# A change to a kernel

A Trainium2 kernel in raw Bass. Each change is traced through the code before it is run; then its result is given, and at the end why.

## The inputs

From the reference program:

~~~python
D_MODEL = 1024
BATCH = 1
SEQ = 256
DEPTH = 1
F32 = jnp.float32
EPS = 1e-6
PLE_DIM = 256
A_HEADS = 8
A_HEAD_DIM = 64
A_WIDTH = A_HEADS * A_HEAD_DIM
MOBA_BLOCK = 256
MOBA_TOPK = 3
MOBA_QCHUNK = 16
SSD_D_INNER = D_MODEL
SSD_HEAD_DIM = 64
SSD_HEADS = SSD_D_INNER // SSD_HEAD_DIM
SSD_GROUPS = 2
SSD_D_STATE = 128
SSD_CONV = 4
SSD_CHUNK = 256
SSD_CONV_DIM = SSD_D_INNER + 2 * SSD_GROUPS * SSD_D_STATE
MOE_GROUPS = 4
MOE_EXPERTS_PER_GROUP = 4
MOE_EXPERTS = MOE_GROUPS * MOE_EXPERTS_PER_GROUP
MOE_TOPK = 2
MOE_D_FF = 512
OFF_Q = 0
OFF_K = OFF_Q + A_WIDTH
OFF_V = OFF_K + A_WIDTH
OFF_Z = OFF_V + A_WIDTH
OFF_XBC = OFF_Z + SSD_D_INNER
OFF_DT = OFF_XBC + SSD_CONV_DIM
OFF_GA = OFF_DT + SSD_HEADS
OFF_GB = OFF_GA + D_MODEL
IN_DIM = OFF_GB + D_MODEL
HEAD_DIM = 64
QBLOCK = 128
EPS_2 = 1e-5
SWA_HEADS = 8
SWA_KV_HEADS = 2
SWA_WINDOW = 128
DIFF_HEADS = 4
NSA_HEADS = 8
NSA_KV_HEADS = 2
CMP_BLOCK = 32
CMP_STRIDE = 16
CMP_HIDDEN = 256
SEL_BLOCK = 64
SEL_TOPN = 16
def setup_inputs(seed=0):
    out = dict(first_inputs(seed))
    for name, value in second_inputs(seed + 1).items():
        if name != "x":
            out[name + "_2"] = value
    return out
def setup_inputs(seed=0):
    import zlib
    import numpy as np
    out = dict(_drawn_inputs(seed))
    spreads = {}
    factors = {'d_skip': 3.87,
     'ssd_norm_g': 2.725,
     'b_rg': 64.0,
     'b_re': 7.096,
     'b_in_2': 4.597,
     'sinks_2': 6.363,
     'diff_lambda_2': 5.271,
     'diff_subln_g_2': 2.838,
     'cmp_pos_2': 8.0,
     'cmp_b1_2': 40.077,
     'cmp_b2_2': 31.769,
     'router_b_2': 5.079,
     'exp_b1_2': 8.0,
     'exp_b2_2': 8.0,
     'ffn_norm_g': 3.987}
    for name, (base, spread) in spreads.items():
        noise = np.random.default_rng([zlib.crc32(name.encode()), seed]).standard_normal(out[name].shape)
        drawn = base * np.exp(spread * noise) if base else spread * noise
        out[name] = jnp.asarray(drawn.astype(out[name].dtype))
    for name, factor in factors.items():
        out[name] = (out[name] * factor).astype(out[name].dtype)
    return out
~~~

## The kernel

This version passes the check below. Parts that the changes do not touch are left out, as marked.

~~~python
from contextlib import ExitStack
import numpy as np
P = 128
T = 256
NT = T // P
D = 1024
KD = D // P
RING = 6
PASS = 4
SLOT = 4096
BIG = 1e30
R_BIG = 12484
# ... lines 13 to 16 left out
def build(nc, a):
# ... lines 18 to 25 left out
    NE1, NE2 = 16, 32
    ctx = ExitStack()
    with ctx:
        sems = {}
        def sem(name):
            if name not in sems:
                sems[name] = ctx.enter_context(nc.semaphore(name))
            return sems[name]
        def sb(name, cols, dt=F32, parts=P):
            return ctx.enter_context(nc.sbuf_tensor(name, [parts, cols], dt))[:, :]
        ring = sb("ring", RING * SLOT)
        X = sb("x_resid", NT * D).rearrange("p (t n) -> p t n", t=NT)
# ... lines 38 to 43 stand in the diff
        PT = r_at.rearrange("p (b m q) -> p b m q", b=2, m=8)
        AT = r_at.rearrange("p (k t) -> p k t", k=KD)
        ident = sb("ident", P)
        DM = sb("dist_causal", 512).rearrange("p (t k) -> p t k", t=2)
        DMW = sb("dist_window", 512).rearrange("p (t k) -> p t k", t=2)
        r_u = sb("r_u", 2048)
# ... lines 50 to 55 left out
        iota = sb("iota", P)
        io32 = iota[:, 0:32]
        ones = sb("ones", 256)
        VT = sb("vec_T", P)
# ... lines 60 to 65 stand in the diff
        lamv = sb("lambda_b", 256)
        sub_g = sb("subln_b", P)
        cb2 = sb("cmp_b2_b", 64)
# ... lines 69 to 71 left out
        wr1 = r_wr1[:, 0:KD * 20].rearrange("p (k n) -> p k n", k=KD)
# ... lines 73 to 81 left out
        sizes = sb("sizes", 34, mybir.dt.int32)
        r_big = sb("r_big", R_BIG)
# ... lines 84 to 110 left out
        HID = take(2048).rearrange("p (b n) -> p b n", b=2)
        GS = take(1024)
        SG = take(1024)
        US = take(1024)
        ACC = take(2048).rearrange("p (t n) -> p t n", t=2)
        b1q = r_big[:, 0:1024].rearrange("p (b n) -> p b n", b=2)
        HIDT = r_big[:, 1024:3072].rearrange("p (b n) -> p b n", b=2)
        HIDF = HID.rearrange("p b n -> p (b n)")
        HTF = HIDT.rearrange("p b n -> p (b n)")
        GSG = r_big[:, 7168:9216]
        lgT = r_big[:, 2048:2304]
        pick = r_big[:, 3072:3584].rearrange("p (b t s) -> p b t s", b=2, t=NT)
        tri = r_big[:, 3072:3584].rearrange("p (t k) -> p t k", t=NT)
        pickT = r_big[:, 3584:3840]
        YS = r_at[:, 0:1024]
        XG = r_at[:, 1024:2048].rearrange("p (k s) -> p k s", k=KD)
# ... lines 127 to 156 left out
        G12 = sb("mod_gates", 2048).rearrange("p (g n) -> p g n", g=2)
        mod_sum = G12[:, 1].rearrange("p (b n) -> p b n", b=2)
# ... lines 159 to 165 stand in the diff
            return w[r0:r0 + nk * P, c0:c0 + n].rearrange("(t p) n -> p t n", p=P)
        items, item_at = [], {}
# ... lines 168 to 172 left out
        for m, (nm, c0) in zip(mods_early[0:6], (("k", W1["k"]), ("v", W1["v"]), ("z0", W1["z"]), ("z1", W1["z"] + 512),
                                                 ("x0", W1["xbc"]), ("x1", W1["xbc"] + 512))):
# ... lines 175 to 203 left out
        for nm, c0, n in (("qa", W2["qa"], 512), ("kva", W2["kva"], 256), ("qb", W2["qb"], 512), ("kb", W2["kb"], 512),
                          ("vb", W2["vb"], 512), ("qc", W2["qc"], 512), ("kvc", W2["kvc"], 256),
                          ("kvs", W2["kvc"] + 256, 256), ("kvw", W2["kvw"], 256)):
# ... lines 207 to 235 left out
        n_s1 = len(seq)
# ... lines 237 to 255 left out
        base_pd2 = len(seq) + 3 * n1_exp
        PD = sem("products_done")
        pair_free = [sem("pair0_free"), sem("pair1_free")]
        gate_free, up_free = sem("gate_psum_free"), sem("up_psum_free")
        slot_loaded = [sem(f"slot{i}_loaded") for i in range(RING)]
        def pair(name):
            return ps[steps[name] % 2]
# ... lines 263 to 267 left out
        def add_maps(kind, tag, w=64):
# ... lines 269 to 300 left out
        def fill_range(c, part):
            at = 4 * (c - n_att1 - 1) + 2 * part
# ... lines 303 to 327 left out
        in_grp = rt_s[:, 194:202].rearrange("p (t n) -> p t n", t=NT)
# ... lines 329 to 335 stand in the diff
        def size_of(eng, e):
# ... lines 337 to 346 stand in the diff
                    with eng.If(size == c):
                        body(w)
        def smallest_first(eng, size, body):
            with eng.If(size == 0):
                body(H4)
            with eng.Else():
                with eng.If(size == 1):
                    body(H2)
                with eng.Else():
                    with eng.If(size == 2):
                        body(P)
                    with eng.Else():
                        body(T)
        @block.sync
        def _(sp):
            loads = {}
            def load(dst, src, s="vectors_loaded"):
                loads[s] = loads.get(s, 0) + 1
                sp.dma_start(dst, src).then_inc(sem(s), 16)
            def ring_load(j, ap, nk, n, wait):
                if wait is not None:
                    sp.wait_ge(PD, wait)
# ... lines 369 to 391 left out
            load(vr2[0:32, :], a["cmp_pos_2"][0].rearrange("j (l r) d -> (j l) (r d)", r=2))
            load(vr2[32:40, :], a["c_2"][0].rearrange("(r n) -> r n", n=P))
            for j in range(RING):
# ... lines 395 to 402 stand in the diff
            for half in range(2):
                load(cb2T[64 * half:64 * half + 64, :], a["cmp_b2_2"][0, 0].rearrange("(n o) -> n o", o=1), "small_loaded")
            for dst, src in ((dtb, a["dt_bias"][0]), (alog, a["a_log"][0]), (dsk, a["d_skip"][0]),
# ... lines 406 to 420 left out
            wd = a["w_down"][0].rearrange("e f d -> (e f) d")
# ... lines 422 to 428 stand in the diff
            def pair1(i, wait_of):
                for k in range(6):
                    expert1((j + k) % RING, k % 3, 2 * i + k // 3, wait_of(k))
# ... lines 432 to 436 left out
            sp.wait_ge(sem("h2_ready"), 1)
# ... lines 438 to 455 left out
            def expert2(slot, part, e, wait):
                sp.wait_ge(PD, wait)
                if part < 4:
                    src, nk = w1e[bass.ds(e * D + 2 * P * part, 2 * P), :], 2
                else:
                    src, nk = w2e[bass.ds(e * D + 512 * (part - 4), 512), :], 4
                dst = ring[:, slot * SLOT:(slot + 1) * SLOT].rearrange("p (t n) -> p t n", t=nk)
                sp.dma_start(dst, src.rearrange("(t p) n -> p t n", p=P)).then_inc(slot_loaded[slot], 16)
            j = base_exp2
            b1e = a["exp_b1_2"][0].rearrange("e (q n) -> (e q) n", q=4)
            def pair2(i, wait_of, first=False):
                for k in range(12):
                    if k % 6 == 0 and not first:
                        sp.wait_ge(PD, wait_of(k))
                        sp.dma_start(b1q[0:97:32, k // 6], b1e[bass.ds(8 * i + 4 * (k // 6), 4), :])\
                            .then_inc(sem(f"b1_loaded{k // 6}"), 16)
                    expert2((j + k) % RING, k % 6, 2 * i + k // 6, wait_of(k))
# ... lines 473 to 482 left out
            def link(ins):
                cnt[0] += 1
                ins.then_inc(sem("pool_step"), 1)
                pool.wait_ge(sem("pool_step"), cnt[0])
# ... lines 487 to 516 left out
        def _(act):
            s = nc.scalar
            cnt = {}
            def link(ins, name="act_step"):
                cnt[name] = cnt.get(name, 0) + 1
                ins.then_inc(sem(name), 1)
                act.wait_ge(sem(name), cnt[name])
            def products(name):
                act.wait_ge(PD, done_value(name))
            def freed(ins, name):
                ins.then_inc(pair_free[steps[name] % 2], 1)
                act.wait_ge(pair_free[steps[name] % 2], steps[name] // 2 + 1)
# ... lines 529 to 542 left out
            def attention(c0, c1):
                for c in range(c0, c1):
# ... lines 545 to 557 left out
                    rows = 15 if kind == "cmp" else P
# ... lines 559 to 562 left out
            def table(func):
# ... lines 564 to 587 left out
            act.wait_ge(sem("small_loaded"), 16 * n_small)
# ... lines 589 to 607 left out
            act.wait_ge(PD, done_value("wo1"))
# ... lines 609 to 617 left out
            def rows_of(b, e):
                got = ps[b - 1].rearrange("p (k s) -> p k s", k=KD)
                def body(w):
                    n = min(w, P)
                    act.wait_ge(sem(f"gathered{b}"), e + 1)
                    s.copy(XG[:, :, 0:n], got[:, :, 0:n]).then_inc(sem(f"xg_ready{b}"), 1)
                return body
            def turned(b, half, e, w):
                act.wait_ge(sem(f"hidden_turned{b}"), b * e + (half + 1))
                s.copy(HIDT[:, half, 0:4 * w], ps[2 - b][:, 0:4 * w]).then_inc(sem(f"hiddenT_ready{b}"), 1)
            def hidden_T2(e, w):
                act.wait_ge(sem("hidden_turned2"), e + 1)
                n = min(8 * w, 1024)
                ins = s.copy(HTF[:, 0:n], ps[0][:, 0:n])
# ... lines 632 to 659 stand in the diff
                products(f"pg{h}")
# ... lines 661 to 670 left out
            for nm, dst in (("ka", ka), ("ksl", ksl), ("kwn", kwn)):
                products(nm)
                src = pair(nm)[:, 0:256]
# ... lines 674 to 739 left out
            act.dma_start(YS[0:32, :], a["exp_b2_2"][0]).then_inc(sem("b2_loaded"), 16)
# ... lines 741 to 748 left out
            with looped(act, 0, NE2) as e:
                size = size_of(act, e)
                def body(w):
                    rows, n = (H2, 512) if w == H4 else (P, 512) if w == H2 else (P, 1024)
                    if w == T:
                        act.wait_ge(sem("up_times_gate"), e + 1)
                        ins = s.activation(GSG, GSG, ACT.Sigmoid, scale=1.702)
                    else:
                        act.wait_ge(sem("gate_limited"), e + 1)
                        ins = s.activation(SG[0:rows, 0:n], GS[0:rows, 0:n], ACT.Sigmoid, scale=1.702)
# ... lines 759 to 765 stand in the diff
            rms(X, 1, "rms_ready", scr=XN[:, 0])
        @block.vector
        def _(dve):
            v = nc.vector
            cnt = {}
            def link(ins, name="dve_step"):
                cnt[name] = cnt.get(name, 0) + 1
                ins.then_inc(sem(name), 1)
                dve.wait_ge(sem(name), cnt[name])
            def flag(name):
                cnt[name] = cnt.get(name, 0) + 1
                dve.sem_inc(sem(name), 1)
            def products(name):
                dve.wait_ge(PD, done_value(name))
            def freed(ins, name):
                ins.then_inc(pair_free[steps[name] % 2], 1)
                dve.wait_ge(pair_free[steps[name] % 2], steps[name] // 2 + 1)
# ... lines 783 to 791 left out
            def scaled_T(names, scale, shift, ready):
                for h in range(2):
                    products(names[h])
                    for k in range(4):
                        kk = 4 * h + k
                        src = pair(names[h])[:, 256 * k:256 * k + 256]
                        if shift is None:
                            ins = v.tensor_scalar(XT[:, kk], src, scale[:, kk:kk + 1], None, ALU.mult)
                        else:
                            ins = v.tensor_scalar(XT[:, kk], src, scale[:, kk:kk + 1], shift[:, kk:kk + 1], ALU.mult,
                                                  ALU.add)
                        if k < 3:
                            link(ins)
                    freed(ins, names[h])
                flag(ready)
# ... lines 807 to 836 left out
            def outputs(c):
# ... lines 838 to 916 left out
            dve.wait_ge(sem("small_loaded"), 16 * n_small)
# ... lines 918 to 996 left out
            for h in range(2):
# ... lines 998 to 1001 left out
                if h == 0:
# ... lines 1003 to 1008 stand in the diff
                link(v.memset(comb0[:, :, 0:1], before_all))
# ... lines 1010 to 1013 left out
            link(v.tensor_tensor(out=stackI, in0=ident[:, 0:32], in1=ident[:, 32:64], op=ALU.add))
# ... lines 1015 to 1027 stand in the diff
                products(part)
                freed(v.tensor_copy(lgT, pair(part)[:, 0:256]), part)
# ... lines 1030 to 1039 left out
            def ranks(n, step_name):
                link(v.tensor_scalar(sel_off[:, :, 0:n], sel[:, :, 0:n], 2.0 * T, -(2.0 * T + 1.0), ALU.mult, ALU.add))
# ... lines 1042 to 1053 stand in the diff
            logit_rows("rp1", "rt1")
            freed(v.tensor_tensor(out=lg1, in0=pair("rt1")[:, 0:40].rearrange("p (t n) -> p t n", t=NT),
                                  in1=over(rb1.unsqueeze(1), [P, NT, 20]), op=ALU.add), "rt1")
# ... lines 1057 to 1076 left out
            def weights1():
                dve.wait_ge(sem("route_exped"), 1)
# ... lines 1079 to 1082 left out
                link(v.reciprocal(w0, total))
                link(v.tensor_tensor(out=w1, in0=w0, in1=exps1[:, :, 4], op=ALU.mult))
# ... lines 1085 to 1092 stand in the diff
            def start_experts(b):
                picks(b, 0, 0)
# ... lines 1095 to 1097 left out
                dve.sem_inc(sem(f"ys_ready{b}"), 1)
# ... lines 1099 to 1109 left out
            dve.sem_inc(sem("pickT_ready1"), 1)
            dve.sem_inc(sem("sg_free"), 1)
# ... lines 1112 to 1130 stand in the diff
            for h in range(2):
                products(f"pp{h}")
# ... lines 1133 to 1138 left out
            dve.wait_ge(sem("p_loaded"), 16 * n_p)
# ... lines 1140 to 1153 left out
            for j in range(2):
                for h in range(2):
                    for r in range(2):
                        src = kraw[64 * h:64 * h + 64, j]
# ... lines 1158 to 1178 left out
            def merge2(b, h):
                products(f"y{b}{h}")
                gate = gates2[b, h]
# ... lines 1182 to 1207 left out
            for b in (2, 1):
                for h in range(2):
# ... lines 1210 to 1220 stand in the diff
                freed(v.tensor_tensor(out=halves(MRG, h), in0=two(f"no{h}"), in1=g1, op=ALU.mult), f"no{h}")
                link(v.tensor_tensor(out=halves(X, h), in0=halves(X, h), in1=halves(MRG, h), op=ALU.add))
# ... lines 1223 to 1245 left out
            dve.sem_inc(sem("outputs_added2"), 1)
            def hidden2(e, w):
                dve.wait_ge(PD, 6 * e + (base_pd2 + 4))
                if w == T:
# ... lines 1250 to 1254 left out
                    gate, up, sig, out = GSG, HIDF, GSG, HIDF
                else:
                    rows, n = (H2, 512) if w == H4 else (P, 512) if w == H2 else (P, 1024)
                    gate, up, sig, out = [x[0:rows, 0:n] for x in (GS, US, SG, HIDF)]
                    g_in, u_in = {H4: (ps[0][0:H2, 0:512], ps[0][H2:P, 0:512]), H2: (ps[0][:, 0:512], ps[0][:, 512:1024]),
                                  P: (ps[0], ps[1])}[w]
                    v.tensor_scalar(gate, g_in, 7.0, None, ALU.min).then_inc(sem("gate_limited"), 1)
# ... lines 1262 to 1269 left out
                v.tensor_tensor(out=out, in0=up, in1=sig, op=ALU.mult).then_inc(sem("hidden_ready2"), 1)
            def outputs_of_all(e):
                dve.wait_ge(PD, 6 * e + (base_pd2 + 6))
# ... lines 1273 to 1277 left out
                v.memset(YS, 0.0).then_inc(sem("ys_ready2"), 1)
            with looped(dve, 0, NE2 // 2) as i:
                for k in range(2):
                    e = 2 * i + k
                    dve.wait_ge(PD, 6 * e + (base_pd2 + 1))
                    picks(2, e + 1, 1 - k)
                    def body(w):
                        hidden2(e, w)
                        dve.wait_ge(sem("hidden_ready2"), e + 1)
                        add_outputs(2, e, ACC)
                        if w == T:
                            dve.wait_ge(sem("outputs_added2"), e + 2)
                            outputs_of_all(e)
# ... lines 1291 to 1294 left out
            dve.wait_ge(sem("outputs_added2"), NE2 + 2)
# ... lines 1296 to 1302 left out
        def _(pe):
# ... lines 1304 to 1312 left out
            def slot(j, nk, n=None):
                pe.wait_ge(slot_loaded[j % RING], uses_before(j))
# ... lines 1315 to 1318 left out
            def lin_T(name, w, xT, nct, nk=KD, c0=0, bias=None):
# ... lines 1320 to 1328 left out
                ins.then_inc(PD, 1)
            def lin_N(name, w, xT, n, nk=KD, c0=0, bias=None):
# ... lines 1331 to 1338 left out
                ins.then_inc(PD, 1)
            def transposes(name, src, k0, n=4):
# ... lines 1341 to 1348 stand in the diff
            def fill(c, part):
# ... lines 1350 to 1367 left out
            def attention(c0, c1):
# ... lines 1369 to 1379 left out
                for c in range(c0, c1):
# ... lines 1381 to 1385 left out
                    rows = 15 if cmp else P
# ... lines 1387 to 1408 left out
            pe.wait_ge(sem("vectors_loaded"), 16 * n_vec)
# ... lines 1410 to 1412 left out
            nc.tensor.transpose(ps[0][:, P:P + 40], vr[0:40, P:2 * P], ident[0:40, 0:40]).then_inc(PD, 1)
# ... lines 1414 to 1436 left out
            pe.wait_ge(sem("small_loaded"), 16 * n_small)
# ... lines 1438 to 1445 left out
            ins.then_inc(PD, 1)
            for k in range(4):
# ... lines 1448 to 1451 left out
                ins.then_inc(PD, 1)
# ... lines 1453 to 1457 left out
            mm(o[:, 16:32], U[:, 1, P:T], da[:, 16:32], start=False, stop=True).then_inc(PD, 1)
            def cum_rows(g):
# ... lines 1460 to 1465 left out
                ins.then_inc(PD, 1)
# ... lines 1467 to 1502 left out
                pe.wait_ge(pair_free[steps[f"mt{h}"] % 2], steps[f"mt{h}"] // 2 + 1)
# ... lines 1504 to 1511 stand in the diff
                for k in range(KD):
                    q = 32 * (k % 4)
                    ins = mm(o[q:q + 32, 0:256], rows[k], XT[:, k], start=(k < 4), stop=(k >= 4))
                ins.then_inc(PD, 1)
            def logits_back(name, turn, n):
# ... lines 1517 to 1520 left out
                ins.then_inc(PD, 1)
            def rows_back(name, t):
# ... lines 1523 to 1525 left out
                ins.then_inc(PD, 1)
            def ranks(n, step_name, turn):
# ... lines 1528 to 1531 left out
                mm(o[:, n:2 * n], tri[:, 1, P:T], sel[:, 1, 0:n], start=True, stop=True).then_inc(PD, 1)
            logits("rp1", [r_wr1[:, 20 * k:20 * k + 32] for k in range(KD)])
            rows_back("hb0", 0)
            logits_back("rt1", 1, 20)
# ... lines 1536 to 1574 stand in the diff
                                for t in range(w // P):
# ... lines 1576 to 1582 stand in the diff
                    return [(ps[0][H4 * q:H4 * q + H4, 0:512], x32, q, H4) for q in range(4)]
                if w == H2:
                    return [(ps[0][H2 * (q % 2):H2 * (q % 2) + H2, 512 * (q // 2):512 * (q // 2) + 512], x64, q, H2)
# ... lines 1586 to 1589 left out
            def up_of_all(e, buf):
# ... lines 1591 to 1593 left out
                pe.sem_inc(sem("whole_expert_begun"), 1)
# ... lines 1595 to 1603 left out
                ins.then_inc(PD, 4)
            def up_slot(j, n, i, size, e, buf):
                pe.wait_ge(slot_loaded[(j + n) % RING], value_of(j + n, i, 6))
                w_ = ring[:, ((j + n) % RING) * SLOT:((j + n) % RING + 1) * SLOT].rearrange("p (t n) -> p t n", t=2)
                def body(w):
                    if w == T:
                        up_of_all(e, buf)
                    else:
# ... lines 1612 to 1636 left out
                        ins.then_inc(PD, 1)
# ... lines 1638 to 1640 left out
            def turn_hidden2(e, size):
                def body(w):
                    if w == T:
                        pe.wait_ge(sem("xg_ready2"), e + 2)
                        for c in range(2 * KD):
                            ins = nc.tensor.transpose(pairs[:, P * c:P * c + P], HIDF[:, P * c:P * c + P], ident)
                    elif w == H4:
                        for c in range(4):
                            ins = nc.tensor.transpose(ps[0][:, H2 * c:H2 * c + H2], HIDF[0:H2, P * c:P * c + P],
                                                      ident[0:H2, 0:H2])
                    else:
                        for c in range(8 * w // P):
                            ins = nc.tensor.transpose(ps[0][:, P * c:P * c + P], HIDF[:, P * c:P * c + P], ident)
                    ins.then_inc(sem("hidden_turned2"), 1)
                in_turn(pe, size, body)
            def down_of_all():
# ... lines 1657 to 1662 left out
                pe.drain().then_inc(PD, 2)
            def down_slot(j, half, i, size):
                pe.wait_ge(slot_loaded[(j + half) % RING], value_of(j + half, i, 6))
                w_ = ring[:, ((j + half) % RING) * SLOT:((j + half) % RING + 1) * SLOT].rearrange("p (t n) -> p t n", t=4)
                def body(w):
                    if w == T:
                        down_of_all()
                        return
                    if w == P:
                        with nc.Fori(0, 2, engines=[pe.engine]) as o_:
                            for f in range(3):
                                at = P * (4 * half + f)
                                mm(pairs[:, bass.ds(o_ * 512 + 2048, 512)], HTF[:, at:at + P],
                                   W2_all[:, bass.ds(o_ * 512 + D * (4 * half + f), 512)],
                                   start=(half == 0 and f == 0), stop=False)
                        at = P * (4 * half + 3)
                        for o_ in range(2):
                            ins = mm(ps[2][:, 512 * o_:512 * o_ + 512], HTF[:, at:at + P],
                                     w_[:, 3, 512 * o_:512 * o_ + 512], start=False, stop=(half == 1))
                        ins.then_inc(PD, 1)
                        return
                    for o_ in range(2):
                        for f in range(4):
                            per = w // H4
                            x = f // per
                            at = 2 * w * f + w * half
                            ins = mm(ps[2][w * x:w * x + w, 512 * o_:512 * o_ + 512], HTF[:, at:at + w],
                                     w_[:, f, 512 * o_:512 * o_ + 512], start=(half == 0 and f % per == 0),
                                     stop=(half == 1 and (f + 1) % per == 0))
                    ins.then_inc(PD, 1)
                in_turn(pe, size, body, (H4, H2, P, T) if half else (H4, H2, P))
            def gather1(e, buf):
# ... lines 1695 to 1699 left out
                ins.then_inc(sem("gathered1"), 1)
# ... lines 1701 to 1707 left out
            def scatter1(e, size):
                pe.wait_ge(sem("ys_ready1"), e + 1)
                def body(w):
                    if w == T:
                        pe.drain().then_inc(sem("scattered1"), 1)
# ... lines 1713 to 1724 stand in the diff
                for t in range(NT):
                    for h in range(2):
# ... lines 1727 to 1755 stand in the diff
                gather1(e + 1, 1 - buf)
# ... lines 1757 to 1763 stand in the diff
                pe.wait_ge(sem("xg_ready2"), e + 1)
                for n in range(4):
                    up_slot(j, n, i, size, e, buf)
# ... lines 1767 to 1770 left out
                turn_hidden2(e, size)
                pe.wait_ge(sem("outputs_added2"), e + 2)
                pe.wait_ge(sem("hiddenT_ready2"), e + 1)
# ... lines 1774 to 1780 stand in the diff
                    i, par = divmod(e, PASS)
                    expert1(i, par, j0 + 3 * par, e, size_of(pe, e), size_of(pe, e - 1))
                pe.wait_ge(sem("pickT_ready1"), n + 1)
# ... lines 1784 to 1795 left out
            pe.wait_ge(sem("p_loaded"), 16 * n_p)
# ... lines 1797 to 1802 left out
            for i in mods_late:
# ... lines 1804 to 1813 left out
                ins.then_inc(PD, 1)
# ... lines 1815 to 1841 left out
            ins.then_inc(PD, 1)
# ... lines 1843 to 1864 left out
            def gate(b, h):
                lin_N(f"g{b}{h}", slot(J[f"gm{b}{h}"], KD), XT, 512, bias=seg(9 + 2 * b + h))
# ... lines 1867 to 1930 left out
~~~

## The check

Each version is built for the chip and then run in the instruction-level simulator with its race detector on. The run must end, and the outputs must be finite and agree with the reference within bounds. A version can fail by a data race, a semaphore race, a deadlock, NaN or inf, wrong values, a read of memory that it has not written, or a refusal by the build. The simulator fills memory that was never written with NaN and refuses most reads of bytes that still belong to an earlier tile.

## Change 1, to the kernel above

~~~diff
--- before.py
+++ after.py
@@ -38,6 +38,7 @@
         XT = sb("x_T", KD * T).rearrange("p (k t) -> p k t", k=KD)
         r_mix = sb("r_mix", 2048)
         XN = r_mix.rearrange("p (t n) -> p t n", t=NT)
+        XN_by_rows = r_mix.rearrange("p (t q k) -> p t k q", t=NT, k=KD)
         SC = r_mix.rearrange("p (b h k) -> p b h k", b=2, h=4)
         MRG = XN
         r_at = sb("r_at", 2048)
@@ -60,6 +61,7 @@
         VT2 = sb("vec_T2", 40)
         modT = sb("mod_T", 32)
         eps = sb("eps", 2)
+        gain1 = sb("ffn_gain", KD)
         dtb, alog, dsk = sb("dt_bias_b", 16), sb("a_log_b", 16), sb("d_skip_b", 16)
         rb1, rb2 = sb("router_bias1", 20), sb("router_bias2", 32)
         snk, nsnk = sb("sinks_b", 8), sb("neg_sinks_b", 8)
@@ -159,7 +161,7 @@
         gate_sum = r_at[:, 0:1024].rearrange("p (b n) -> p b n", b=2)
         growA = G12[:, 0]
         growF = r_u[:, 0:1024]
-        slots_of = r_u[:, 1024:1536]
+        slot_table = {1: r_big[:, 2304:2816], 2: r_u[:, 1024:1536]}
         pairs = ctx.enter_context(nc.psum_tensor("pairs", [P, 4096], F32))[:, :]
         ps = [pairs[:, 1024 * i:1024 * i + 1024] for i in range(4)]
         def blk(w, r0, nk, c0, n):
@@ -329,7 +331,7 @@
         wts1 = rt_s[:, 202:208].rearrange("p (n t) -> p n t", t=NT)
         lg2 = rt_s[:, 128:192].rearrange("p (t n) -> p t n", t=NT)
         sum2 = rt_s[:, 192:194]
-        n_vec, n_small, n_p = 11, 19, 20
+        n_vec, n_small, n_p = 11, 20, 20
         block = ctx.enter_context(nc.Block())
         H2 = P // 2
         H4 = P // 4
@@ -337,10 +339,6 @@
             return eng.value_load(sizes[0:1, bass.ds(e + 1, 1)], min_val=0, max_val=3)
         def looped(eng, start, end):
             return nc.Fori(start, end, engines=[eng.engine], hint_back_edge=True)
-        def by_size(eng, size, body):
-            for c, w in enumerate((H2, P, T)):
-                with eng.If(size == c):
-                    body(w)
         def in_turn(eng, size, body, widths=(32, 64, 128, 256)):
             for c, w in enumerate((H4, H2, P, T)):
                 if w in widths:
@@ -395,8 +393,9 @@
                 ap, nk, n = front1[j]
                 ring_load(j, ap, nk, n, None)
             load(wdt[:, :, :], blk(w_in, 0, KD, W1["dt"], 16), "small_loaded")
-            load(wr1[:, :, 0:4], blk(a["w_rg"][0], 0, KD, 0, 4), "small_loaded")
-            load(wr1[:, :, 4:20], blk(a["w_re"][0], 0, KD, 0, 16), "small_loaded")
+            load(wr1[:, :, 0:4], a["w_rg"][0].rearrange("(p t) n -> p t n", p=P), "small_loaded")
+            load(wr1[:, :, 4:20], a["w_re"][0].rearrange("(p t) n -> p t n", p=P), "small_loaded")
+            load(gain1, a["ffn_norm_g"][0].rearrange("(p t) -> p t", p=P), "small_loaded")
             load(wr2[:, :, :], blk(a["router_w_2"][0], 0, KD, 0, 32), "small_loaded")
             for j in range(2):
                 load(cw2[:, j], blk(a["cmp_w2_2"][0, j], 0, 2, 0, 64), "small_loaded")
@@ -422,7 +421,8 @@
             def expert1(slot, kind, e, wait):
                 w, nk, n = ((wg, KD, 512), (wu, KD, 512), (wd, 4, 1024))[kind]
                 sp.wait_ge(PD, wait)
-                src = w[bass.ds(e * (nk * P), nk * P), :].rearrange("(t p) n -> p t n", p=P)
+                rows = w[bass.ds(e * (nk * P), nk * P), :]
+                src = rows.rearrange("(t p) n -> p t n" if kind == 2 else "(p t) n -> p t n", p=P)
                 dst = ring[:, slot * SLOT:(slot + 1) * SLOT].rearrange("p (t n) -> p t n", t=nk)
                 sp.dma_start(dst, src).then_inc(slot_loaded[slot], 16)
             j = n_front1
@@ -632,28 +632,32 @@
                 if w == T:
                     ins = s.copy(HTF[:, 1024:2048], ps[1])
                 ins.then_inc(sem("hiddenT_ready2"), 1)
-            def outputs_and_picks(b, e, w, pd_down):
-                n = 512 if b == 1 and w == H2 else 1024
+            def outputs_out(b, e, w, pd_down):
+                n = 512 if b == 1 and w <= H2 else 1024
                 if b == 1 or w != T:
                     act.wait_ge(PD, pd_down)
                     s.copy(YS[:, 0:n], ps[2][:, 0:n]).then_inc(sem(f"ys_ready{b}"), 1)
+            def picks_out(b, e):
                 act.wait_ge(sem(f"pick_turned{b}"), e + 1)
                 s.copy(pickT, ps[1][:, 0:256]).then_inc(sem(f"pickT_ready{b}"), 1)
-            act.wait_ge(sem("gathered1"), 1)
-            by_size(act, size_of(act, 0), rows_of(1, 0))
+            smallest_first(act, size_of(act, 0), rows_of(1, 0))
             with looped(act, 0, n1_exp) as e:
                 size, size_next = size_of(act, e), size_of(act, e + 1)
-                def body(w):
+                def gate(w):
                     act.wait_ge(PD, 3 * e + (n_s1 + 1))
                     act.wait_ge(sem("sg_free"), e + 1)
-                    s.activation(SG[:, 0:4 * w], ps[0][:, 0:4 * w], ACT.Silu).then_inc(gate_free, 1)
+                    if w == H4:
+                        ins = s.activation(SG[0:H2, 0:256], ps[0][H2:P, 0:256], ACT.Silu)
+                    else:
+                        ins = s.activation(SG[:, 0:4 * w], ps[0][:, 0:4 * w], ACT.Silu)
+                    ins.then_inc(gate_free, 1)
                     turned(1, 0, e, w)
-                    by_size(act, size_next, rows_of(1, e + 1))
-                    outputs_and_picks(1, e, w, 3 * e + (n_s1 + 3))
-                by_size(act, size, body)
-            for h in range(2):
-                products(f"p{h}")
-                freed(s.copy(XT[:, 4 * h:4 * h + 4], pair(f"p{h}")), f"p{h}")
+                def outputs(w):
+                    outputs_out(1, e, w, 3 * e + (n_s1 + 3))
+                smallest_first(act, size, gate)
+                smallest_first(act, size_next, rows_of(1, e + 1))
+                smallest_first(act, size, outputs)
+                picks_out(1, e)
             products("ptr")
             freed(s.copy(pT, pair("ptr")[:, 0:512]), "ptr")
             for h in range(2):
@@ -759,7 +763,8 @@
                     ins.then_inc(sem("sig_ready"), 1)
                     rows_of(2, e + 1)(P)
                     hidden_T2(e, w)
-                    outputs_and_picks(2, e, w, 6 * e + (base_pd2 + 6))
+                    outputs_out(2, e, w, 6 * e + (base_pd2 + 6))
+                    picks_out(2, e)
                 smallest_first(act, size, body)
             table(ACT.Sqrt)
             act.wait_ge(sem("moe2_added"), 1)
@@ -1003,6 +1008,12 @@
                     mod_added(6)
                     mod_added(7)
                     mod_scale(24, 24)
+            def slots_of_sizes(table):
+                for c, w in enumerate((H4, H2)):
+                    link(v.tensor_copy(table[:, P * c:P * c + P].rearrange("p (q s) -> p q s", s=w),
+                                       iota[:, 0:w].unsqueeze(1).broadcast_to([P, P // w, w])))
+                link(v.tensor_copy(table[:, 2 * P:4 * P].rearrange("p (q s) -> p q s", s=P),
+                                   iota.unsqueeze(1).broadcast_to([P, 2, P])))
             def routing_ahead(n, before_all):
                 link(v.memset(rank[:, :, 32:33], -1.0))
                 link(v.memset(rank[:, :, n:n + 1], -1.0))
@@ -1015,13 +1026,14 @@
             for q in range(2, 4):
                 link(v.tensor_tensor(out=stackI, in0=stackI, in1=ident[:, 32 * q:32 * q + 32], op=ALU.add))
             routing_ahead(n1_exp, 0.0)
+            slots_of_sizes(slot_table[1])
             for h in range(2):
                 products(f"wo{h}")
                 freed(v.tensor_tensor(out=halves(X, h), in0=two(f"wo{h}"), in1=halves(X, h), op=ALU.add), f"wo{h}")
             flag("resid_ready")
             scale_rows(XN, src=X)
             flag("h2n_ready")
-            scaled_T(("ht0", "ht1"), VT[:, 8:16], None, "h2_ready")
+            scaled_T(("ht0", "ht1"), gain1, None, "h2_ready")
             def over(x, shape):
                 return x.broadcast_to(shape)
             def logit_rows(part, name):
@@ -1042,12 +1054,9 @@
                 products(step_name)
                 cum = pair(step_name)[:, 0:2 * n].rearrange("p (t e) -> p t e", t=NT)
                 some = rt_s[0:1, 194:194 + n] if n == NE2 else rt_s[0:1, 210:210 + n]
-                if n == NE2:
-                    link(v.tensor_scalar(some, cum[0:1, 0], float(P // 4), None, ALU.is_gt))
-                    link(v.scalar_tensor_tensor(out=some, in0=cum[0:1, 0], scalar=float(P // 2), in1=some,
-                                                op0=ALU.is_gt, op1=ALU.add))
-                else:
-                    link(v.tensor_scalar(some, cum[0:1, 0], float(P // 2), None, ALU.is_gt))
+                link(v.tensor_scalar(some, cum[0:1, 0], float(P // 4), None, ALU.is_gt))
+                link(v.scalar_tensor_tensor(out=some, in0=cum[0:1, 0], scalar=float(P // 2), in1=some,
+                                            op0=ALU.is_gt, op1=ALU.add))
                 link(v.scalar_tensor_tensor(out=sizes[0:1, 1:n + 1], in0=cum[0:1, 0], scalar=float(P), in1=some,
                                             op0=ALU.is_gt, op1=ALU.add))
                 freed(v.tensor_tensor(out=rank[:, :, 0:n], in0=cum, in1=sel_off[:, :, 0:n], op=ALU.add), step_name)
@@ -1085,8 +1094,8 @@
                 for q, w in enumerate((w0, w1)):
                     link(v.tensor_tensor(out=one[q], in0=one[q], in1=over(w.unsqueeze(2), [P, NT, 16]), op=ALU.mult))
                 link(v.tensor_tensor(out=comb[:, :, 0:16], in0=one[0], in1=one[1], op=ALU.add))
-            def picks(b, e, buf):
-                slots = iota if b == 1 else slots_of[:, bass.ds(size_of(dve, e) * P, P)]
+            def picks(b, e, buf, size=None):
+                slots = slot_table[b][:, bass.ds((size_of(dve, e) if size is None else size) * P, P)]
                 for t in range(NT):
                     ins = v.tensor_scalar(pick[:, buf, t], slots, rank[:, t, bass.ds(e, 1)], None, ALU.is_equal)
                 ins.then_inc(sem(f"picked{b}"), 1)
@@ -1112,19 +1121,26 @@
             with looped(dve, 0, n1_exp // 2) as i:
                 for k in range(2):
                     e = 2 * i + k
+                    size, size_next = size_of(dve, e), size_of(dve, e + 1)
                     dve.wait_ge(PD, 3 * e + (n_s1 + 1))
-                    picks(1, e + 1, 1 - k)
+                    picks(1, e + 1, 1 - k, size_next)
                     dve.wait_ge(PD, 3 * e + (n_s1 + 2))
                     dve.wait_ge(gate_free, e + 1)
+                    dve.sem_inc(sem("gate_seen"), 1)
                     def body(w):
                         n = 4 * w
-                        v.tensor_tensor(out=HID[:, 0, 0:n], in0=ps[1][:, 0:n], in1=SG[:, 0:n], op=ALU.mult)\
-                            .then_inc(sem("hidden_ready1"), 1)
-                    by_size(dve, size_of(dve, e), body)
+                        if w == H4:
+                            ins = v.tensor_tensor(out=HID[0:H2, 0, 0:256], in0=ps[0][0:H2, 0:256], in1=SG[0:H2, 0:256],
+                                                  op=ALU.mult)
+                        else:
+                            ins = v.tensor_tensor(out=HID[:, 0, 0:n], in0=ps[1][:, 0:n], in1=SG[:, 0:n], op=ALU.mult)
+                        ins.then_inc(sem("hidden_ready1"), 1)
+                    smallest_first(dve, size, body)
                     dve.wait_ge(sem("hidden_ready1"), e + 1)
                     dve.sem_inc(sem("sg_free"), 1)
                     add_outputs(1, e, X)
                     dve.wait_ge(sem("outputs_added1"), e + 1)
+                    dve.sem_inc(sem("rows_added1"), 1)
             add_outputs(1, n1_exp, X)
             dve.wait_ge(sem("outputs_added1"), n1_exp + 1)
             flag("moe1_added")
@@ -1210,11 +1226,7 @@
                     merge2(b, h)
             routing_ahead(NE2, 1.0)
             link(v.memset(ACC, 0.0))
-            for c, w in enumerate((H4, H2)):
-                link(v.tensor_copy(slots_of[:, P * c:P * c + P].rearrange("p (q s) -> p q s", s=w),
-                                   iota[:, 0:w].unsqueeze(1).broadcast_to([P, P // w, w])))
-            link(v.tensor_copy(slots_of[:, 2 * P:4 * P].rearrange("p (q s) -> p q s", s=P),
-                               iota.unsqueeze(1).broadcast_to([P, 2, P])))
+            slots_of_sizes(slot_table[2])
             for h in range(2):
                 products(f"no{h}")
                 g1 = G12[:, 0, 512 * h:512 * h + 512].unsqueeze(1).broadcast_to([P, 2, 512])
@@ -1341,8 +1353,8 @@
                 out = begin(name).rearrange("p (c t) -> p c t", t=T)
                 for k in range(n):
                     for t in range(NT):
-                        ins = nc.tensor.transpose(out[:, k, P * t:P * t + P], src[:, t, P * (k0 + k):P * (k0 + k) + P],
-                                                  ident)
+                        cols = src[:, t, k0 + k] if len(src.shape) == 4 else src[:, t, P * (k0 + k):P * (k0 + k) + P]
+                        ins = nc.tensor.transpose(out[:, k, P * t:P * t + P], cols, ident)
                 ins.then_inc(PD, 1)
             def seg(s_, off=0):
                 return 32 * (s_ % 4), 512 * (s_ // 4) + off
@@ -1504,8 +1516,8 @@
             for h in range(2):
                 lin_N(f"wo{h}", slot(I[f"wo{h}"], KD), AT1, 512)
             pe.wait_ge(sem("h2n_ready"), 1)
-            transposes("ht0", XN, 0)
-            transposes("ht1", XN, 4)
+            transposes("ht0", XN_by_rows, 0)
+            transposes("ht1", XN_by_rows, 4)
             pe.wait_ge(sem("h2_ready"), 1)
             def logits(part, rows):
                 o = begin(part)
@@ -1536,39 +1548,56 @@
             rows_back("hb1", 1)
             ranks(n1_exp, "rk1", 1)
             all_free("rk1")
-            def half_up(j, load_value, dst, size):
+            def slot1(j, nk):
+                return ring[:, (j % RING) * SLOT:(j % RING + 1) * SLOT].rearrange("p (t n) -> p t n", t=nk)
+            def half_up(j, load_value, e, size, up):
                 pe.wait_ge(slot_loaded[j % RING], load_value)
-                w_ = ring[:, (j % RING) * SLOT:(j % RING + 1) * SLOT].rearrange("p (t n) -> p t n", t=KD)
+                w_, dst = slot1(j, KD), ps[1 if up else 0]
                 def body(w):
-                    if w == H2:
-                        parts = [(dst[H2 * h:H2 * h + H2, 0:256], lambda k: XG[:, k, 0:H2], 256 * h, 256)
+                    if up and w != H4:
+                        pe.wait_ge(sem("pickT_ready1"), e + 1)
+                    if w == H4:
+                        both = (w_, slot1(j - 1, KD))
+                        parts = [(ps[0][H4 * q:H4 * q + H4, 0:256], lambda k: XG[:, k, 0:H4], both[q // 2], 256 * (q % 2), 256)
+                                 for q in range(4)]
+                    elif w == H2:
+                        parts = [(dst[H2 * h:H2 * h + H2, 0:256], lambda k: XG[:, k, 0:H2], w_, 256 * h, 256)
                                  for h in range(2)]
                     elif w == P:
-                        parts = [(dst[:, 0:512], lambda k: XG[:, k], 0, 512)]
+                        parts = [(dst[:, 0:512], lambda k: XG[:, k], w_, 0, 512)]
                     else:
-                        parts = [(dst[:, 512 * t:512 * t + 512], lambda k, t=t: XT[:, k, P * t:P * t + P], 0, 512)
+                        parts = [(dst[:, 512 * t:512 * t + 512], lambda k, t=t: XT[:, k, P * t:P * t + P], w_, 0, 512)
                                  for t in range(NT)]
                     for k in range(KD):
-                        for out, stat, c0, n in parts:
-                            ins = mm(out, stat(k), w_[:, k, c0:c0 + n], start=(k == 0), stop=(k == KD - 1))
-                    ins.then_inc(PD, 1)
-                by_size(pe, size, body)
+                        for out, stat, rows, c0, n in parts:
+                            ins = mm(out, stat(k), rows[:, k, c0:c0 + n], start=(k == 0), stop=(k == KD - 1))
+                    ins.then_inc(PD, 2 if w == H4 else 1)
+                in_turn(pe, size, body, (H4, H2, P, T) if up else (H2, P, T))
             def turn_hidden(size):
                 src = HID[:, 0]
                 def body(w):
-                    for c in range(4 * w // P):
-                        ins = nc.tensor.transpose(ps[1][:, P * c:P * c + P], src[:, P * c:P * c + P], ident)
+                    if w == H4:
+                        for c in range(2):
+                            ins = nc.tensor.transpose(ps[1][:, H2 * c:H2 * c + H2], src[0:H2, P * c:P * c + P],
+                                                      ident[0:H2, 0:H2])
+                    else:
+                        for c in range(4 * w // P):
+                            ins = nc.tensor.transpose(ps[1][:, P * c:P * c + P], src[:, P * c:P * c + P], ident)
                     ins.then_inc(sem("hidden_turned1"), 1)
-                by_size(pe, size, body)
+                in_turn(pe, size, body)
             def half_down(j, load_value, size):
                 pe.wait_ge(slot_loaded[j % RING], load_value)
-                w_ = ring[:, (j % RING) * SLOT:(j % RING + 1) * SLOT].rearrange("p (t n) -> p t n", t=4)
+                w_ = slot1(j, 4)
                 def body(w):
-                    for f in range(4):
+                    for f in (0, 2, 1, 3) if w == H4 else range(4):
                         beg, end = f == 0, f == 3
                         for h in range(2):
                             cols = w_[:, f, 512 * h:512 * h + 512]
-                            if w == H2:
+                            if w == H4:
+                                at, to = H2 * (f % 2) + H4 * (f // 2), H2 * h + H4 * (f // 2)
+                                ins = mm(ps[2][to:to + H4, 0:512], HTF[:, at:at + H4], cols, start=(f % 2 == 0),
+                                         stop=(f % 2 == 1))
+                            elif w == H2:
                                 at = P * (f % 2) + H2 * (f // 2)
                                 ins = mm(ps[2][H2 * h:H2 * h + H2, 0:512], HTF[:, at:at + H2], cols, start=beg, stop=end)
                             else:
@@ -1576,7 +1605,7 @@
                                     ins = mm(ps[2 + t][:, 512 * h:512 * h + 512],
                                              HTF[:, 512 * t + P * f:512 * t + P * f + P], cols, start=beg, stop=end)
                     ins.then_inc(PD, 1)
-                by_size(pe, size, body)
+                in_turn(pe, size, body)
             def up_parts(w):
                 x32, x64, x128 = [lambda k, n=n: XG[:, k, 0:n] for n in (H4, H2, P)]
                 if w == H4:
@@ -1713,12 +1742,12 @@
                         return
                     for t in range(NT):
                         for h in range(2):
-                            r = slice(H2 * h, H2 * h + H2) if w == H2 else slice(0, P)
-                            y = YS[r, 0:512] if w == H2 else YS[:, 512 * h:512 * h + 512]
+                            r = slice(H2 * h, H2 * h + H2) if w <= H2 else slice(0, P)
+                            y = YS[r, 0:512] if w <= H2 else YS[:, 512 * h:512 * h + 512]
                             ins = mm(ps[2 + t][:, 512 * h:512 * h + 512], pickT[r, P * t:P * t + P], y, start=True,
                                      stop=True)
                     ins.then_inc(sem("scattered1"), 1)
-                by_size(pe, size, body)
+                in_turn(pe, size, body)
             def scatter2(e):
                 pe.wait_ge(sem("ys_ready2"), e + 1)
                 pe.wait_ge(sem("pickT_ready2"), e + 1)
@@ -1727,29 +1756,18 @@
                         ins = mm(ps[2 + t][:, 512 * h:512 * h + 512], pickT[:, P * t:P * t + P],
                                  YS[:, 512 * h:512 * h + 512], start=True, stop=True)
                 ins.then_inc(sem("scattered2"), 1)
-            def turn_picks1(buf, size):
-                def body(w):
-                    for t in range(NT):
-                        o = ps[1][:, P * t:P * t + P]
-                        if w == H2:
-                            for h in range(2):
-                                ins = mm(o[H2 * h:H2 * h + H2, :], pick[:, buf, t, 0:H2], ident, start=True, stop=True)
-                        else:
-                            ins = nc.tensor.transpose(o, pick[:, buf, t], ident)
-                    ins.then_inc(sem("pick_turned1"), 1)
-                by_size(pe, size, body)
-            def turn_picks2(buf):
+            def turn_picks(b, buf):
                 for t in range(NT):
                     ins = nc.tensor.transpose(ps[1][:, P * t:P * t + P], pick[:, buf, t], ident)
-                ins.then_inc(sem("pick_turned2"), 1)
+                ins.then_inc(sem(f"pick_turned{b}"), 1)
             def value_of(j, i, nk):
                 return 16 * (PASS * nk // RING) * i + uses_before(j)
             def expert1(i, par, j, e, size, size_before):
                 buf = par % 2
                 pe.wait_ge(sem("xg_ready1"), e + 1)
-                half_up(j, value_of(j, i, 3), ps[0], size)
+                half_up(j, value_of(j, i, 3), e, size, False)
+                half_up(j + 1, value_of(j + 1, i, 3), e, size, True)
                 pe.wait_ge(sem("pickT_ready1"), e + 1)
-                half_up(j + 1, value_of(j + 1, i, 3), ps[1], size)
                 scatter1(e, size_before)
                 pe.wait_ge(sem("hidden_ready1"), e + 1)
                 turn_hidden(size)
@@ -1757,7 +1775,7 @@
                 pe.wait_ge(sem("outputs_added1"), e + 1)
                 pe.wait_ge(sem("hiddenT_ready1"), e + 1)
                 half_down(j + 2, value_of(j + 2, i, 3), size)
-                turn_picks1(buf, size)
+                turn_picks(1, buf)
             def expert2(i, par, j, e, size):
                 buf = par % 2
                 pe.wait_ge(sem(f"b1_loaded{buf}"), 16 * (PASS // 2) * i + 16 * (par // 2) + 16)
@@ -1774,7 +1792,7 @@
                 for half in range(2):
                     down_slot(j + 4, half, i, size)
                 pe.wait_ge(sem("xg_ready2"), e + 2)
-                turn_picks2(buf)
+                turn_picks(2, buf)
             def experts1(j0, n):
                 gather1(0, 0)
                 for e in range(n):
~~~

### Trace

**Step 1. Hunks in order.**
- `XN_by_rows`: strided view of `r_mix`.
- `gain1`: 8 columns of SBUF.
- `slots_of` becomes `slot_table`; entry 1 is `r_big[:, 2304:2816]`.
- `n_small` goes 19 to 20; `by_size` is deleted.
- sync: `wr1` loads use "(p t)", `gain1` is loaded, gate/up expert weights use "(p t)".
- ACT: `outputs_and_picks` is split, the first expert loop gains H4, and the `p0`/`p1` copies into `XT` are removed.
- DVE: `slots_of_sizes`, `gain1` in `scaled_T`, 4-way sizes in `ranks`, `picks` with a size, H4 in the expert loop, new `gate_seen` and `rows_added1`.
- PE: strided transposes, H4 forms of `half_up`, `turn_hidden`, `half_down`, `scatter1`, one `turn_picks`.

**Step 2. Does the feature permutation agree everywhere?** `r_mix.rearrange("p (t q k) -> p t k q", t=NT, k=KD)` gives column 8q+k of token block t. Its transpose puts feature 8q+k on partition q of `XT[:, k]`. `gain1` holds element 8p+t at [p, t]; `wr1` and the gate/up weights put row 8p+t at [p, t]. The contraction pairs equal features. `w_down` keeps "(t p)" because it contracts over hidden units. The body of `rows_back` is left out, so its row order is not shown.

**Step 3. Vector load count.** One load is added under "small_loaded", and `n_small` rises by one to 20, so waits ask for 320. `gain1` is written before its read in `scaled_T`, since DVE passes `dve.wait_ge(sem("small_loaded"), 16 * n_small)` earlier. That closes it.

**Step 4. Slot table 1 in `r_big`.** Columns 2304:2816 sit between `lgT` (2048:2304) and `pick`/`tri` (3072). `HIDT` spans 1024:3072, but the first expert phase uses `HIDT[:, 0]`, columns 1024:2048; at w = T the copy covers 4·256 = 1024 columns. No overlap there. Which `take` buffers of the earlier phase cover those bytes is left out. Table contents: offset 0 has period 32, offset 128 period 64, offsets 256 and 384 plain iota, matching sizes 0 to 3.

**Step 5. H4 trip, gate and up.** For size 0 the gate call emits nothing, as its widths are `(H2, P, T)`. The up call writes four 32-row tiles of `ps[0]`, columns 0:256: up in rows 0:64, gate in rows 64:128, each a different quadrant. `mm` restarts at k = 0 in each, and zero regions are per bank and quadrant, so no group clears another. `PD` rises by 2, so with the down product each expert still adds 3. ACT waits for 3e+n_s1+1, reads `ps[0][H2:P, 0:256]` and increments `gate_free`; DVE waits for +2 and for `gate_free` before reading `ps[0][0:H2]`. ACT and DVE therefore do not read the bank together.

The gate slot j−1 is also waited for: the first `half_up` executes `pe.wait_ge(slot_loaded[j % RING], load_value)` outside `body`.

**Step 6. H4 trip, down and scatter.** `HID[0:64, 0, 0:256]` turns into `HTF[:, 64c + 32r]` for hidden block f = c + 2r. `at = H2 * (f % 2) + H4 * (f // 2)` selects that. Output rows are 64h + 32r; f = 0 and 2 start, 1 and 3 stop, in separate quadrants. The two partial sums per half are added by `scatter1` with 64 rows of `pickT`, since the period-32 table repeats the picks. ACT copies 512 columns for w <= H2, which is what is read.

**Step 7. `ps[1]` in the H4 case.** Up does not wait for `pickT_ready1` inside `body`, but it writes only `ps[0]`. `expert1` then waits for `pickT_ready1` ≥ e+1 before `turn_hidden` writes `ps[1]`. For the other sizes the wait is in the body. Thus the ACT read of `ps[1]` is ordered before the overwrite.

**Step 8. Initial size.** `scatter1(0, ...)` uses `sizes[0]`; its initial value is set on lines left out, so which branch trip 0 takes cannot be read. The new increments `gate_seen` and `rows_added1` have no printed wait and block nothing.

**Step 9. The removed ACT copies.** Before:
`products(f"p{h}")` and `freed(s.copy(XT[:, 4 * h:4 * h + 4], pair(f"p{h}")), f"p{h}")` for h = 0, 1.
`products` looks up `done_value("p0")` and `freed` looks up `steps["p0"]`, so both names are numbered steps. No hunk changes `seq`, `steps` or the PE part after the first experts, so the steps keep their numbers. Does another engine now free them? The added DVE and ACT lines hold no `p0` or `p1`; `pp{h}` is another name. Nothing takes over the job, and nothing else in the diff writes `XT` there.

**Step 10. Counting `pair_free`.** `freed` adds 1 to `pair_free[steps[name] % 2]` and then waits for `steps[name] // 2 + 1`. That is a running count: in the passing code each step of a parity contributes one. Suppose `p0` has step s. Without its increment, the semaphore of that parity stops at s // 2. The next step of that parity that is freed, s+2m, brings it at most to s // 2 + m, while its own `freed` waits for s // 2 + m + 1. No later increment can come, because that engine is blocked in the wait and later steps of the pair need this one. `p0` and `p1` together leave their counts short by two in all.

For `ptr`, ACT has `products("ptr")` and then `freed(s.copy(pT, pair("ptr")[:, 0:512]), "ptr")` right after the loop. If `p0`/`p1` precede `ptr`, as the removed order has it, ACT stalls in that wait at the latest. PE may stall first if `begin` waits for a freed pair (body left out). Either way the stall is certain and independent of data.

**Step 11. Weighing.** The missing frees are certain on every schedule. The `XT` that `pg0` would have read is also stale, but execution stops before outputs exist. A race over `r_big` in slot table 1 would come earlier in time, yet no printed line shows one. The H4 path closes by steps 5 to 7. The forecast is that the run stops in the simulator with engines waiting on `pair0_free`/`pair1_free` after the first expert loop.

Verdict before the run: it deadlocks (chance of passing: 4 in 100).

### Result

The version failed with a data race.

~~~text
RaceCondition: Single-core race (core 0)
WRITE(sizes) without proper synchronization with prior op READ(sizes) which is Activation_sequencer instruction #106, but this WRITE is only synchronized with Activation_sequencer instructions through #101.
Prior Instruction I-649 : ACT TensorLoad wait:S[route_exped]>=1 out=[R[Activation_tmp_load_sizes_648]] in=[dt.int32@sizes_set+1:[[34, 1], [1, 1]]] 
Current Instruction I-1865 : DVE TensorScalarPtr wait:S[dve_step]>=172 out=[dt.int32@sizes_set+1:[[34, 1], [1, 16]]] in=[dt.float32@pairs_set+1024:[[4096, 1], [1, 16]], 128, dt.float32@route_set+210:[[228, 1], [1, 16]]] op0=AluOpType.is_gt reverse0=False op1=AluOpType.add reverse1=False apply_transpose=False is_tensor_scalar_addr=False is_scalar_tensor_tensor=True is_tensor_tensor_scan=False negate_second_output=False  update:S[dve_step]++1
~~~

## Trying a fix

The current instruction is the DVE write of `sizes[0:1, 1:17]` in `ranks`; the prior one is the ACT load of `sizes` column 1, which had waited only for `route_exped` at 1. That load is `size_of(act, 0)`. The change deleted `act.wait_ge(sem("gathered1"), 1)` in front of it. The wait in `rows_of` comes inside the branches, after the load, so ACT can pick its branch from an unwritten size. A repair must order the load after `ranks`: `gathered1` likely follows `picked1`, which DVE raises after `ranks`, and the passing kernel used it. The same hunk deleted the `p0`/`p1` copies into `XT`; steps 9 and 10 of the trace show the missing `freed` counts, so they are restored too.

~~~diff
--- before.py
+++ after.py
@@ -641,4 +641,5 @@
                 act.wait_ge(sem(f"pick_turned{b}"), e + 1)
                 s.copy(pickT, ps[1][:, 0:256]).then_inc(sem(f"pickT_ready{b}"), 1)
+            act.wait_ge(sem("gathered1"), 1)
             smallest_first(act, size_of(act, 0), rows_of(1, 0))
             with looped(act, 0, n1_exp) as e:
@@ -659,4 +660,7 @@
                 smallest_first(act, size, outputs)
                 picks_out(1, e)
+            for h in range(2):
+                products(f"p{h}")
+                freed(s.copy(XT[:, 4 * h:4 * h + 4], pair(f"p{h}")), f"p{h}")
             products("ptr")
             freed(s.copy(pT, pair("ptr")[:, 0:512]), "ptr")
~~~

The load now follows the first gather, hence the picks and the DVE write of `sizes`. The wait is satisfied by an increment that PE makes without ACT's help, as in the passing kernel, so it adds no cycle. The restored copies bring both pair counts and `XT` back to the old ones. What remains is risk hidden behind the first message: the bytes of `r_big` under slot table 1, the initial `sizes[0]` and the H4 path. Passing is likelier than not. Chance of passing: 83 in 100.

The patched version passed the check.

The pass confirms that the race over `sizes` is gone and shows no second fault; the `p0`/`p1` lines were not tested alone, and the version was not run on a chip. The patch cures the fault and keeps the change's aims. "had waited only for `route_exped`" is too strong: that is the wait printed on the load. "an unwritten size" is too: the initial contents are left out. That PE signals "without ACT's help" was a guess at `gather1`'s left-out lines. That `gathered1` follows the picks, and so the write of `sizes`, rests on the same lines; the pass under the race detector bears it out.

## Why change 1 failed

The rule comes from the message and the code: a write to `sizes` on one engine and a read of the same element on another must be ordered by a semaphore, and here the read has to follow the write, since its value picks the branch. Before the change `act.wait_ge(sem("gathered1"), 1)` protected the load.

The stall has its own rule, from `freed`: each step of a parity must add its one to `pair_free`, or the next `freed` of that parity waits for a count that never comes. The removed `p0`/`p1` lines had kept it.

A chip is open to the same race: the Trainium skill's page "Trainium Architecture — The Big Picture" says that the engines run in parallel unless a semaphore orders them, and calls unsynchronized access a real hazard. A stale size can make ACT copy too few columns of `XG` (not run).

The trace in hindsight. Step 1 already failed: its ACT line lists the removed `p0`/`p1` copies but not the removed `act.wait_ge(sem("gathered1"), 1)`, and no later step visited it. Step 8 looked only at `sizes[0]` for PE and never asked who orders ACT's load of element 1 after the DVE write.

Steps 9 and 10 describe a second fault, the lost `pair_free` increments. It lies after the expert loop, so the race is met first. The stall was never run, and the patched version does not have it, because it restores the copies and frees.

Step 11's forecast was wrong in ranking that stall first: the run ended earlier, in the race. Step 11's claim that `pg0` reads `XT` rests on no printed line. The H4 counts of steps 5 and 6 hold on recount.

To carry over. When a diff deletes a semaphore wait in front of a load from memory that another engine writes, check which wait still stands before the load itself; a wait after the load, such as one inside the branch that it chooses, does not order the load after the write that sets the value.
